# A change to a kernel

A Trainium2 kernel in raw Bass. Each change is traced through the code before it is run; then its result is given, and at the end why.

## The inputs

From the reference program:

~~~python
D_MODEL = 1024
BATCH = 1
SEQ = 256
DEPTH = 2
CHUNK = 64
MIX_WIDTH = D_MODEL
RWKV_HEADS = 8
RWKV_HEAD_DIM = 64
RWKV_WIDTH = RWKV_HEADS * RWKV_HEAD_DIM
DECAY_LORA = 64
ICL_LORA = 64
GATE_LORA = 128
RWKV_IN = 3 * RWKV_WIDTH + DECAY_LORA + ICL_LORA + GATE_LORA
RET_HEADS = 4
RET_QK_DIM = 64
RET_V_DIM = 128
RET_QK_WIDTH = RET_HEADS * RET_QK_DIM
RET_V_WIDTH = RET_HEADS * RET_V_DIM
RET_IN = 2 * RET_QK_WIDTH + 2 * RET_V_WIDTH
PROJ_WIDTH = RWKV_IN + RET_IN
D_FF = 2816
ROPE_BASE = 10000.0
NORM_EPS = 1e-6
LN_X_EPS = 64e-5
HEAD_DIM = 64
A_Q_HEADS = 8
A_KV_HEADS = 2
A_GROUP = A_Q_HEADS // A_KV_HEADS
WINDOW = 128
BLOCK = 128
ROPE_THETA = 500000.0
ROPE_DIM = HEAD_DIM // 4
A_WIDTH = A_Q_HEADS * HEAD_DIM
KV_WIDTH = A_KV_HEADS * HEAD_DIM
B_GROUPS = 8
B_GROUP_DIM = 64
B_WIDTH = B_GROUPS * B_GROUP_DIM
CHUNK_2 = 128
EVEN_IN_WIDTH = A_WIDTH + 2 * KV_WIDTH + 2 * B_WIDTH
EVEN_MIX_WIDTH = A_WIDTH + B_WIDTH
POOL_WINDOWS = (2, 4, 8, 16)
MEM_LEN = 256
def setup_inputs(seed=0):
    out = dict(first_inputs(seed))
    for name, value in second_inputs(seed + 1).items():
        if name != "x":
            out[name + "_2"] = value
    return out
def setup_inputs(seed=0):
    import zlib
    import numpy as np
    out = dict(_drawn_inputs(seed))
    spreads = {}
    factors = {'ln_x_b': 2.745,
     'l0_sinks_2': 8.0,
     'l0_sgu_ln_g_2': 2.97,
     'l0_sgu_ln_b_2': 8.0,
     'l1_ln3_b_2': 2.861}
    for name, (base, spread) in spreads.items():
        noise = np.random.default_rng([zlib.crc32(name.encode()), seed]).standard_normal(out[name].shape)
        drawn = base * np.exp(spread * noise) if base else spread * noise
        out[name] = __import__('jax').numpy.asarray(drawn.astype(out[name].dtype))
    for name, factor in factors.items():
        out[name] = (out[name] * factor).astype(out[name].dtype)
    return out
~~~

## The kernel

This version passes the check below. Parts that the changes do not touch are left out, as marked.

~~~python
from contextlib import ExitStack
import numpy as np
import concourse.bass as bass
from concourse import mybir
F32 = mybir.dt.float32
F32R = mybir.dt.float32r
BF16 = mybir.dt.bfloat16
I32 = mybir.dt.int32
ALU = mybir.AluOpType
ACT = mybir.ActivationFunctionType
AX = mybir.AxisListType
ds = bass.ds
P = 128
D = 1024
S = 256
# ... lines 16 to 119 left out
def both_blocks(nc, A, out):
    ctx = ExitStack()
    with ctx:
# ... lines 123 to 126 left out
        PS = ctx.enter_context(nc.psum_tensor("PS", [P, 8, 512], F32))
# ... lines 128 to 146 left out
        zero = sb("zero", [P, 512], BF16)
# ... lines 148 to 235 left out
        iota, before, ones = (rt_tab[:, c0:c0 + P] for c0 in (R_IOTA, R_BEFORE, R_ONE))
# ... lines 237 to 327 left out
        t_ready = sem("t_ready")
# ... lines 329 to 414 left out
        def _(sp):
# ... lines 416 to 503 left out
            for l in range(DEPTH):
                w = {n: A[f"l{l}_{n}_2"] for n in ("w_in", "w_out", "xq", "xkv", "xo", "e_gate", "e_up", "e_down")}
# ... lines 506 to 563 left out
        def _(pool):
# ... lines 565 to 568 left out
            with pool.Fori(0, DEPTH) as l:
# ... lines 570 to 573 left out
                for t in range(NT):
                    for lev in range(6):
                        for hf in range(2):
# ... lines 577 to 581 left out
                            else:
                                pool.wait_ge(q_psum, 24 * l + 12 * t + 2 * lev - 2 + hf + 1)
                                if lev == 1:
                                    pool.wait_ge(t_ready, 24 * l + 12 * t + hf + 1)
# ... lines 586 to 594 left out
        def _(act):
# ... lines 596 to 627 left out
            def experts(l):
# ... lines 629 to 654 left out
                for i in range(NR + 1):
                    if i < NR:
# ... lines 657 to 664 left out
                        for _ in range(6):
# ... lines 666 to 672 left out
                    else:
# ... lines 674 to 676 left out
                        for _ in range(3):
# ... lines 678 to 786 left out
            def split_chunks(count, width=512):
                nonlocal q
                for _ in range(count):
# ... lines 790 to 894 left out
        def _(dve):
            nc.vector.memset(zero[:], 0.0).then_inc(setup, 1)
# ... lines 897 to 971 left out
            with dve.Fori(0, DEPTH) as l:
# ... lines 973 to 1087 left out
                for t in range(NT):
# ... lines 1089 to 1096 left out
                    for lev in range(6):
                        for hf in range(2):
# ... lines 1099 to 1101 left out
                            if lev == 0:
# ... lines 1103 to 1106 left out
                                TTop(TT[:, hs], Aoff[:, hs], idb, ALU.add).then_inc(t_ready, 1)
# ... lines 1108 to 1119 left out
                            dve.wait_ge(t_ready, base - 1)
                            if lev < 5:
                                TTop(fl(TM), fl(TM), PS[:, 4 + hf, :], ALU.add)
                            TTop(fl(TT), fl(TT), PS[:, 6 + hf, :], ALU.add).then_inc(t_ready, 1)
# ... lines 1124 to 1183 left out
            def split_chunks(count, width=512):
                nonlocal q
                for _ in range(count):
# ... lines 1187 to 1311 left out
            def experts(l):
                t0 = 4 * TURNS_FFN + ND * TURNS_E * l
                t_end = t0 + ND * TURNS_E
                def fill(count):
                    if l == 0:
                        split_chunks(count)
# ... lines 1318 to 1419 left out
                for i in range(NR + 1):
# ... lines 1421 to 1424 left out
                                out_e(i - 2)
                            split_e()
                            if i == 1:
                                gated_e(0)
                            hidden_e(i - 1)
                        for c in range(6):
                            split_e()
                            if i == 0 and c == 1:
                                add(ND - 1)
                        if i:
                            split_e()
                            split_e()
                            gated_e(i)
                            split_e()
                            split_e()
                    else:
                        split_e()
                        out_e(i - 2)
                        hidden_e(i - 1)
                        for _ in range(3):
                            split_e()
                        out_e(i - 1)
                for t in range(NT):
                    dve.wait_ge(y_done, NT * l + t + 1)
                    own(TTop(x[:, t], x[:, t], acc[:, t * D:(t + 1) * D], ALU.add))
            turn_for_group(8, W0)
            turn_rows(9, memT)
            for l in range(DEPTH):
                n = 28 if l == 0 else 42
                r = 10 if l == 0 else 16
                if l == 0:
                    window_attention()
                    turn_for_group(10)
                    residual(n)
                    r = 11
                else:
                    split_chunks(6)
                    turn_for_group(15, S)
                    split_chunks(2, S)
                    for j in range(2):
                        dve.wait_ge(group_done, 40 + j + 1 + CR)
                        bs = slice(4 * j, 4 * j + 4)
                        src = PS[:, 2 * j:2 * j + 2, :].rearrange("p b (k s) -> p (b k) s", k=2)
                        TTop(mapT[:, bs], src, bc(pscale[:, bs], S), ALU.mult)
                        own(TTop(xTh[:, bs], src, bc(pscale[:, bs], S), ALU.mult))
                        TTop(xTl[:, bs], mapT[:, bs], xTh[:, bs].bitcast(F32), ALU.subtract).then_inc(group_out, 1)
                        split_chunks(1)
                    residual(n)
                    r = 16
                layer_norm(3 * l, RSQ * DEPTH + 2 + 3 * l)
                turn_for_group(r)
                split_chunks(6)
                memory_attention(l)
                if l == 0:
                    dve.wait_ge(mem_split, 1)
                    TTop(meml[:], memT, memh[:].bitcast(F32), ALU.subtract).then_inc(mem_split, 1)
                    dve.wait_ge(mem_split, 2)
                turn_for_group(r + 1)
                residual(n + 4)
                layer_norm(3 * l + 1, RSQ * DEPTH + 3 + 3 * l)
                if l == 0:
                    turn_for_group(r + 2)
                else:
                    dve.sem_inc(xn_ready, 1)
                    turn_split(r + 2)
                experts(l)
                layer_norm(3 * l + 2, RSQ * DEPTH + 4 + 3 * l, True)
                if l == 0:
                    turn_for_group(14)
        @block.tensor
        def _(pe):
            mm = nc.tensor.matmul
            pe.wait_ge(tab_in, 16)
            pe.wait_ge(setup, 3)
            for m in range(3):
                pe.sem_inc(used[m], 1)
            pe.sem_inc(chunk_used, 4)
            pe.sem_inc(group_done, CR)
            pe.sem_inc(group_out, CR)
            def keep_busy(rounds, bank=7):
# ... lines 1505 to 1510 stand in the diff
                    for n in range(4):
                        last = nc.tensor.transpose(PS[:, 4 + b, n * P:(n + 1) * P], src[:, n % 2, (2 * b + n // 2) * P:(2 * b + n // 2 + 1) * P], ident)
                    last.then_inc(xT_psum, 1)
                turned(r)
            def turned(r):
                pe.wait_ge(xT_act, 4 * r + 4)
                hold(pe, xT_dve, 4 * r + 4)
            def gate_up(turn, j):
                for m in range(2):
                    pe.wait_ge(lo_done[m], 2 * turn + j + 1 + CR)
                    if m == 0:
                        pe.wait_ge(hT_ready, 2 * turn + j + 1)
                    for k in range(KB):
                        out_, ks = PS[:, 4 + j, m * S:(m + 1) * S], slice(k * P, (k + 1) * P)
                        mm(out_, whi[:, m, ks], xTh[:, k, :], start=(k == 0), stop=False)
                        mm(out_, whi[:, m, ks], xTl[:, k, :], start=False, stop=False)
                        last = mm(out_, wlo[:, m, ks], xTh[:, k, :], start=False, stop=(k == KB - 1))
                    last.then_inc(used[m], 1)
            def down(turn, j, opens=None, ends=False):
                pe.wait_ge(lo_done[2], 2 * turn + j + 1 + CR)
                pe.wait_ge(hT_ready, 2 * turn + j + 1 + CR)
                if opens is not None:
                    pe.wait_ge(acc_free, opens)
                for t in range(NT):
                    ts = slice(t * P, (t + 1) * P)
                    for n in range(2):
                        out_, ns = PS[:, 2 * t + n, :], slice(n * 512, (n + 1) * 512)
                        mm(out_, hTh[:, j, ts], whi[:, 2, ns], start=(opens is not None), stop=False, skip_group_check=True)
                        mm(out_, hTh[:, j, ts], wlo[:, 2, ns], start=False, stop=False, skip_group_check=True)
                        last = mm(out_, hTl[:, j, ts], whi[:, 2, ns], start=False, stop=False, skip_group_check=True)
                    if ends and t == 0:
                        last.then_inc(tile_done, 1)
                last.then_inc(used[2], 1)
            def step(turn, j, opens=None):
                gate_up(turn + j, 1 - j)
                down(turn, j, opens)
            def ffn(t0):
                for b in range(4):
                    mm(PS[:, b, :], zero[:, 0:P], zero[:], start=True, stop=False, skip_group_check=True)
                gate_up(t0, 0)
                with pe.Fori(0, TURNS_FFN - 1) as g:
                    for j in range(2):
                        step(t0 + g, j)
                step(t0 + TURNS_FFN - 1, 0)
                down(t0 + TURNS_FFN - 1, 1, ends=True)
                keep_busy(5)
            def count(l):
                pe.wait_ge(routed, 5 * l + 1)
                for t in range(NT):
                    last = mm(PS[:, UB, 0:NE], ones, sel[:, t * NE:(t + 1) * NE], start=(t == 0), stop=(t == 1))
                last.then_inc(rt_psum, 1)
            def position(l):
                pe.wait_ge(routed, 5 * l + 2)
                mm(PS[:, UB, 32:32 + NE], before, selr[:, 0:NE], start=True, stop=True)
                mm(PS[:, UB, 32 + NE:32 + 2 * NE], ones, selr[:, 0:NE], start=True, stop=False)
                mm(PS[:, UB, 32 + NE:32 + 2 * NE], before, selr[:, NE:2 * NE], start=False, stop=True).then_inc(rt_psum, 1)
            def gather(l):
                pe.wait_ge(routed, 5 * l + 4)
                pe.wait_ge(routed, 5 * l + 3)
                mm(PS[:, UB, 64:64 + NE], zero[:, 0:P], zero[:, 0:NE], start=True, stop=False, skip_group_check=True)
                for i in range(NR):
                    for t in range(NT):
                        c = t * NE + ND + i
                        last = mm(PS[0:CAPS[i], UB, 64 + ND + i:65 + ND + i], pick[:, t, SLOT_AT[i]:SLOT_AT[i + 1]].bitcast(F32), wr[:, c:c + 1],
                                  start=False, stop=False, skip_group_check=True)
                last.then_inc(rt_psum, 1)
                for i in range(NR):
                    for t in range(NT):
                        c0 = i % 2 * S + t * P
                        last = nc.tensor.transpose(PS[0:CAPS[i], TURN_BANKS[i // 2], c0:c0 + P], pick[:, t, SLOT_AT[i]:SLOT_AT[i + 1]].bitcast(F32), ident)
                    if i % 2 or i == NR - 1:
                        last.then_inc(pickT_psum, 1)
                pe.wait_ge(xr_split, 2 * l + 2)
                for u in range(UNITS):
                    c0, c1 = GATHERS[u // 2 % 2]
                    if u < 6:
                        pe.wait_ge(pickT_ready, NR * l + 2 * u + 2)
                    elif u % 2 == 0:
                        pe.wait_ge(gat_hi, UNITS // 2 * l + (u - 6) // 2 + 1)
                    else:
# ... lines 1591 to 1599 left out
            def experts(l):
# ... lines 1601 to 1603 left out
                def up_or_gate(i, bank, first, count):
                    nonlocal n
                    C, c0 = CAPS[i], SLOT_AT[i]
                    for c in range(first, first + count):
                        pe.wait_ge(e_lo, NC * l + n + 1)
                        hi, lo = e_w(n)
                        for k in range(2):
                            kk_, ws = 2 * c + k, slice(k * 512, (k + 1) * 512)
                            mm(PS[0:C, bank, :], xgh[:, kk_, c0:c0 + C], hi[:, ws], start=(kk_ == 0), stop=False)
                            mm(PS[0:C, bank, :], xgh[:, kk_, c0:c0 + C], lo[:, ws], start=False, stop=False)
                            last = mm(PS[0:C, bank, :], xgl[:, kk_, c0:c0 + C], hi[:, ws], start=False, stop=(kk_ == KB - 1))
# ... lines 1615 to 1640 left out
                def scatter(i):
                    C = CAPS[i]
                    if i == 0:
                        pe.wait_ge(acc_free, (ND + 1) * (l + 1))
                        for b in range(4):
                            mm(PS[:, b, :], zero[:, 0:P], zero[:], start=True, stop=False, skip_group_check=True)
# ... lines 1647 to 1690 left out
                            mm(out_, of[0][:, k, ts], wlo[:, at[c], ws], start=False, stop=False)
                            last = mm(out_, of[1][:, k, ts], whi[:, at[c], ws], start=False, stop=(k == KB - 1))
                    last.then_inc(chunk_used, 1)
                group_end(n4)
            def mix_at(n):
                return tuple((4 * n + c) % 3 for c in range(4))
            keep_busy(3)
            with pe.Fori(0, DEPTH) as l:
                turn_rows(4 * l)
                ffn(2 * TURNS_FFN * l)
                turn_rows(4 * l + 1)
                for n in range(8):
                    group(10 * l + n, 10 * l + n, 10 * l + n, n % 2, GW, mix_at(n))
                    if n == 3:
                        pe.wait_ge(lora_act, 2 * l + 2)
                        pe.wait_ge(shifted, l + 1)
                        for b in range(2):
                            for t in range(NT):
                                last = nc.tensor.transpose(PS[:, 4, (2 * b + t) * P:(2 * b + t + 1) * P], proj[:, t, 1536 + b * P:1536 + (b + 1) * P], ident)
                        last.then_inc(lT_psum, 1)
                    if n == 4:
                        pe.wait_ge(lT_ready, l + 1)
                        pe.wait_ge(param_in, 160 * l + 160)
                        for t in range(NT):
                            ts = slice(t * P, (t + 1) * P)
                            mm(PS[:, 6 + t, :], lT[0:64, 0, ts], WL[0:64], start=True, stop=True)
                            last = mm(PS[:, 4 + t, :], lT[64:128, 0, ts], WL[64:128], start=True, stop=True)
                        last.then_inc(lora_out, 1)
                    if n == 5:
                        pe.wait_ge(z_ready, 2 * l + 2)
                        for t in range(NT):
                            last = mm(PS[:, 6 + t, :], lT[:, 1, t * P:(t + 1) * P], GL, start=True, stop=True)
                        last.then_inc(gate_psum, 1)
                        pe.wait_ge(sig_ready, 2 * l + 1)
                        for t in range(NT):
                            last = mm(PS[:, 4 + t, :], tab[:, T_CUMI:T_CUMI + P], sw[:, t], start=True, stop=True)
                        last.then_inc(cumi_psum, 1)
                    if n == 6:
                        pe.wait_ge(g_ready, l + 1)
                        for t in range(NT):
                            mm(PS[:, 6 + t, :], tab[:, T_CUMX:T_CUMX + P], sw[:, t], start=True, stop=True)
                        pe.wait_ge(exp_ready, 2 * l + 1)
                        for t in range(NT):
                            for q in range(4):
                                c0 = (4 * t + q) * 2
                                last = mm(PS[:, 4, c0:c0 + 2], sw[:, t, q * P:(q + 1) * P], tab[:, T_TOT:T_TOT + 2], start=True, stop=True)
                        last.then_inc(cumx_psum, 1)
                pe.wait_ge(qk_rot, 2 * l + 2)
                pe.wait_ge(exp_ready, 2 * l + 2)
                for q in range(4):
                    for t in range(NT):
                        n = 2 * q + t
                        last = nc.tensor.transpose(PS[:, 4 + n // 4, (n % 4) * P:(n % 4 + 1) * P],
                                                   qk[:, t, 2 * q:2 * q + 2, :].rearrange("p h n -> p (h n)"), ident)
                last.then_inc(qkT_psum, 1)
                pe.wait_ge(qkT_ready, l + 1)
                pe.wait_ge(group_out, 10 * l + 8 + CR)
                def scores(h):
                    b, q = 64 * (h % 2), h // 2
                    if h >= 2:
                        pe.wait_ge(ret_p, 4 * l + h - 1)
                    mm(PS[:, 6 + h % 2, 0:S], qkT[b:b + 64, 2 + q, 0, :], qkT[b:b + 64, q, :, :].rearrange("p t n -> p (t n)"), start=True, stop=True)
                    mm(PS[:, 6 + h % 2, S:S + P], qkT[b:b + 64, 2 + q, 1, :], qkT[b:b + 64, q, 1, :], start=True, stop=True).then_inc(ret_s, 1)
                def values(h):
                    pe.wait_ge(ret_p, 4 * l + h + 1)
                    v = [proj[:, t, VCOL + h * P:VCOL + (h + 1) * P] for t in range(NT)]
                    o = [PS[:, t, h * P:(h + 1) * P] for t in range(NT)]
                    mm(o[0], PT[:, h % 2, 0:P], v[0], start=True, stop=True)
                    mm(o[1], PT[:, h % 2, P:2 * P], v[0], start=True, stop=False)
                    return mm(o[1], PT[:, h % 2, 2 * P:3 * P], v[1], start=False, stop=True)
                scores(0)
                scores(1)
                values(0)
                scores(2)
                values(1)
                scores(3)
                values(2)
                values(3).then_inc(ret_o, 1)
                pe.wait_ge(ret_oc, l + 1)
                pe.wait_ge(ret_p, 4 * l + 4)
# ... lines 1771 to 1776 stand in the diff
                        qs = slice(q * P, (q + 1) * P)
                        nc.tensor.transpose(PS[:, q // 2, (q % 2) * 256:(q % 2) * 256 + P], tl[:, 0, t, qs], ident)
                        nc.tensor.transpose(PS[:, q // 2, (q % 2) * 256 + P:(q % 2) * 256 + 256], tl[:, 3, t, qs], ident)
                        nc.tensor.transpose(PS[:, 2, qs], tl[:, 1, t, qs], ident)
                        last = nc.tensor.transpose(PS[:, 3, qs], tl[:, 2, t, qs], ident)
                    last.then_inc(tr_psum, 1)
                    pe.wait_ge(tr_act, 2 * l + t + 1)
                    pe.wait_ge(tr_dve, 2 * l + t + 1)
                    for h in range(RH):
                        b, q = 64 * (h % 2), h // 2
                        if h >= 4:
                            pe.wait_ge(L_ready, 16 * l + 8 * t + h - 3)
                        mm(PS[:, 4 + h % 4, 0:256], BT[b:b + 64, q, :], ART[b:b + 64, q, :], start=True, stop=True)
                        mm(PS[:, 4 + h % 4, 256:512], KT[b:b + 64, q, :], ART[b:b + 64, q, :], start=True, stop=True).then_inc(L_psum, 1)
                    v = [proj[:, t, 2 * RW + h * RN:2 * RW + (h + 1) * RN] for h in range(RH)]
                    for h in range(RH):
                        pe.wait_ge(L_ready, 16 * l + 8 * t + h + 1)
                        last = mm(PS[:, 0, h * RN:(h + 1) * RN], Lm[:, h, 256:384], v[h], start=True, stop=True)
                    last.then_inc(av_psum, 1)
                    for lev in range(6):
                        for hf in range(2):
                            base = 24 * l + 12 * t + 2 * lev + hf
                            pe.wait_ge(aoff_ready, base + 1)
                            if lev:
                                pe.wait_ge(t_ready, base - 1)
                                if lev > 1:
                                    pe.wait_ge(q_ready, 20 * l + 10 * t + 2 * (lev - 2) + hf + 1)
                            for h in range(4 * hf, 4 * hf + 4):
                                last = mm(PS[:, 2 + hf, (h % 4) * P:(h % 4 + 1) * P], Aoff[:, h], TM[:, h] if lev else ident, start=True, stop=True)
                            last.then_inc(q_psum, 1)
                        if lev == 0:
                            continue
                        for hf in range(2):
                            pe.wait_ge(q_ready, 20 * l + 10 * t + 2 * (lev - 1) + hf + 1)
                            for h in range(4 * hf, 4 * hf + 4):
                                hs = slice((h % 4) * P, (h % 4 + 1) * P)
                                if lev < 5:
# ... lines 1814 to 1819 stand in the diff
                        last = mm(PS[b:b + 64, 1, q * P:(q + 1) * P], tl[:, 0, t, h * RN:(h + 1) * RN], TT[:, h], start=True, stop=True)
                    last.then_inc(gT_psum, 1)
                    pe.wait_ge(av_ready, 2 * l + t + 1)
                    for hf in range(2):
                        ch = 2 * t + hf
                        rows = slice(64 * hf, 64 * hf + 64)
                        if hf == 0:
                            for h in range(RH):
                                last = mm(PS[:, 2, h * RN:(h + 1) * RN], TT[:, h], AV[:, h * RN:(h + 1) * RN],
# ... lines 1829 to 1839 stand in the diff
                        for q in range(4):
                            qs = slice(q * P, (q + 1) * P)
                            mm(PS[:, 3, qs], tl[rows, 1, t, qs], U[rows, qs], start=True, stop=False)
                            last = mm(PS[:, 3, qs], tl[rows, 2, t, qs], proj[rows, t, 2 * RW + q * P:2 * RW + (q + 1) * P], start=False, stop=True)
                        last.then_inc(z_psum, 1)
                    for h in range(RH):
                        b, q = 64 * (h % 2), h // 2
                        hs = slice(h * RN, (h + 1) * RN)
                        mm(PS[:, 1, hs], Lm[:, h, 128:256], U[:, hs], start=(h == 0), stop=False, skip_group_check=True)
                        mm(PS[:, 1, hs], Lm[:, h, 384:512], v[h], start=False, stop=False, skip_group_check=True)
                    for q in range(4):
                        for hf in range(2):
                            ch = 2 * t + hf
                            if ch:
                                last = mm(PS[64 * hf:64 * hf + 64, 1, q * P:(q + 1) * P], ART[:, q, P + 64 * hf:P + 64 * hf + 64],
                                          Zs[:, ch - 1, q, :], start=False, stop=False, skip_group_check=True)
                    last.then_inc(y_psum, 1)
                keep_busy(5)
                turn_rows(4 * l + 2)
                for j in range(2):
                    group(10 * l + 8 + j, 10 * l + 8 + j, 10 * l + 8 + j, j, 512, mix_at(8 + j))
                keep_busy(4)
                turn_rows(4 * l + 3)
                ffn(2 * TURNS_FFN * l + TURNS_FFN)
            n4 = 10 * DEPTH
            ns = 10 * DEPTH
            def group2(n, width, of=(xTh, xTl)):
                nonlocal n4, ns
                group(n, n4, ns, n % 2, width, of=of)
                n4, ns = n4 + 1, ns + 1
            def memory_values(n):
                nonlocal n4
                slot = n % 2
                pe.wait_ge(group_out, n + 1)
                for c in range(4):
                    pe.wait_ge(chunk_in[c], 16 * n4 + 16)
                    w = chunk_raw(c, 2, 512)
                    for t in range(NT):
                        for i in range(2):
                            last = mm(PS[:, 2 * slot + t, :], memT[:, 2 * c + i, t * P:(t + 1) * P], w[:, i, :],
                                      start=(c == 0 and i == 0), stop=(c == 3 and i == 1))
                    last.then_inc(chunk_used, 1)
                group_end(n4)
                n4 += 1
            def group_turned(n, split, of=(xTh, xTl)):
                nonlocal n4, ns
                slot = n % 2
                pe.wait_ge(group_out, n + 1)
                for c in range(4):
                    if split:
                        pe.wait_ge(chunk_lo, 4 * ns + c + 1 + 4)
                    else:
                        pe.wait_ge(chunk_in[c], 16 * n4 + 16)
                    w = chunk_raw(c, 2, 512)
                    for f in range(4):
                        out_ = PS[:, 2 * slot + f // 2, (f % 2) * S:(f % 2 + 1) * S]
                        for i in range(2):
                            k, ws = 2 * c + i, slice(i * 512 + f * P, i * 512 + (f + 1) * P)
                            opens, closes = k == 0 and f % 2 == 0, k == KB - 1
                            if split:
                                mm(out_, whi[:, SPLIT_AT[c], ws], of[0][:, k, :], start=opens, stop=False, skip_group_check=True)
                                mm(out_, whi[:, SPLIT_AT[c], ws], of[1][:, k, :], start=False, stop=False, skip_group_check=True)
                                last = mm(out_, wlo[:, SPLIT_AT[c], ws], of[0][:, k, :], start=False, stop=closes, skip_group_check=True)
                            else:
                                last = mm(out_, w[:, i, f * P:(f + 1) * P], memT[:, k, :], start=opens, stop=closes, skip_group_check=True)
                    last.then_inc(chunk_used, 1)
                group_end(n4)
                n4 += 1
                ns += split
            turn_rows(8, x)
            pe.wait_ge(par2_in, 192)
            turn_rows(9, mem)
            for l in range(DEPTH):
                n = 20 if l == 0 else 38
                for j in range(4 if l == 0 else 2):
                    group2(n + j, W0 if l == 0 else 512)
                n += 4 if l == 0 else 2
                if l == 0:
                    for j in range(2):
                        group_turned(n + j, False)
# ... lines 1920 to 2037 left out
                if l == 0:
# ... lines 2039 to 2042 left out
                    count(l)
# ... lines 2044 to 2047 left out
                else:
                    keep_busy(4)
                    count(l)
# ... lines 2051 to 2076 left out
~~~

## The check

Each version is built for the chip and then run in the instruction-level simulator with its race detector on. The run must end, and the outputs must be finite and agree with the reference within bounds. A version can fail by a data race, a semaphore race, a deadlock, NaN or inf, wrong values, a read of memory that it has not written, or a refusal by the build. The simulator fills memory that was never written with NaN and refuses most reads of bytes that still belong to an earlier tile. The race detector takes semaphore waits and drains, with what follows from them, as order. Queue order serves between TensorE's matmuls and transposes, except in the row-tile case below; on another engine it does not order a compute instruction's write after an earlier compute instruction's read, whatever the distance. It also counts as data races, when nothing orders them, two engines on one PSUM bank and 32-partition quadrant, reads included; two matmuls from different row tiles of one tiling mode into one bank and quadrant; and two Pool instructions in which different Q7 cores both read or both write the same 16 partitions, the cores being counted from each operand's start partition. A wait on an engine's compute instruction covers its earlier compute instructions. Most reads of SBUF or PSUM bytes last written under another tensor's name are refused, padding included.

## Change 1, to the kernel above

~~~diff
--- before.py
+++ after.py
@@ -1505,6 +1505,9 @@
                 with pe.Fori(0, rounds):
                     for _ in range(8):
                         mm(PS[:, bank, :], zero[:, 0:P], zero[:], start=True, stop=True)
+            def warm(count, bank=5):
+                for _ in range(count):
+                    mm(PS[:, bank, :], zero[:, 0:P], zero[:], start=True, stop=True)
             def turn_rows(r, src=xn):
                 pe.wait_ge(xn_ready, r + 1)
                 for b in range(4):
@@ -1771,6 +1774,7 @@
                 pe.wait_ge(tilde, l + 1)
                 for t in range(NT):
                     if t:
+                        warm(3)
                         pe.wait_ge(y_ready, 2 * l + t)
                         pe.wait_ge(z_state, 3 * l + 2)
                     for q in range(4):
@@ -1814,6 +1818,8 @@
                                     mm(PS[:, 4 + hf, hs], TT[:, h], QM[:, h], start=True, stop=True)
                                 last = mm(PS[:, 6 + hf, hs], QM[:, h], TT[:, h], start=True, stop=True)
                             last.then_inc(t_psum, 1)
+                    pe.wait_ge(t_ready, 24 * l + 12 * t + 11)
+                    warm(3)
                     pe.wait_ge(t_ready, 24 * l + 12 * t + 12)
                     for h in range(RH):
                         b, q = 64 * (h % 2), h // 2
@@ -1829,11 +1835,13 @@
                                           start=(h == 0), stop=False, skip_group_check=True)
                             pe.wait_ge(gT_ready, 2 * l + t + 1)
                         if ch:
+                            warm(4)
                             pe.wait_ge(z_state, 3 * l + ch)
                             for q in range(4):
                                 last = mm(PS[rows, 2, q * P:(q + 1) * P], tl[:, 3, t, q * P + 64 * hf:q * P + 64 * hf + 64],
                                           Zs[:, ch - 1, q, :], start=False, stop=False, skip_group_check=True)
                         last.then_inc(u_psum, 1)
+                        warm(3)
                         pe.wait_ge(u_ready, 4 * l + ch + 1)
                         if ch == 3:
                             break
~~~

### Trace

1. The hunks, in order.
 - `warm(count, bank=5)` is defined: K=128 bf16 matmuls of `zero` into `PS[:, 5, :]`, all partitions, 512 fp32 columns, `start=True, stop=True`, with no increment.
 - `warm(3)` for t=1, ahead of the `y_ready` wait.
 - After the level loop, a new wait on `t_ready` for 24l+12t+11, then `warm(3)`, then the old wait for +12.
 - In the chunk loop, `warm(4)` ahead of the `z_state` wait when `ch` is nonzero, and `warm(3)` between the `u_psum` increment and the `u_ready` wait.

2. Operands. `zero` is `[P, 512]` BF16, written by `nc.vector.memset(zero[:], 0.0).then_inc(setup, 1)`. PE runs `pe.wait_ge(setup, 3)` before everything and `keep_busy` already reads the same slices. The output is 512 fp32 in one bank, the limit the Trainium skill's PSUM page gives. `warm` neither assigns nor returns `last`, so `last.then_inc(u_psum, 1)` still marks the chunk's real matmul. Legal.

3. Who uses bank 5 before the level loop? In the t-loop, scores go to `PS[:, 4 + h % 4, ...]`, so h=1 and h=5 use bank 5. PE waits `L_ready` for each of the eight heads before its `Lm` product. The levels then write `PS[:, 4 + hf, hs]`, bank 5 for hf=1, for lev 1 to 4 (`if lev < 5` on the DVE side). Any older reader of bank 5 already had to be ordered before the existing level-1 writes, and every `warm` stands later on PE than those for t=0.

4. Second site: is `t_ready` +11 early enough? Take l=0, t=0. Level 0 gives counts 1 and 2 (hf 0, 1); level 1 gives 3 and 4; level 4 gives 9 and 10; level 5 gives 11 and 12. Bank 5 is last read at lev=4, hf=1 by `TTop(fl(TM), fl(TM), PS[:, 4 + hf, :], ALU.add)`. That instruction carries no increment, but the next DVE one, the TT add, brings the count to 10. Count 11 belongs to lev=5, hf=0, later on DVE, and a wait on an engine's compute instruction covers its earlier compute instructions. While `warm` runs, DVE may be in lev=5, hf=1, which reads `PS[:, 6 + hf, :]`, bank 7. No shared bank. For l=1, t=1 the base is 36, so 47 and 48; the same margin holds.

5. Can the new wait hang or be met by the wrong increment? Count 11 needs the lev=5, hf=0 product, whose `last.then_inc(t_psum, 1)` PE has already issued, and the old code waits for 12 next. The printed increments of `t_ready` are both DVE's, in one order; nothing printed clears it. Lines 1108 to 1119 are left out, but the passing DVE and PE waits use the same count scheme, in which `base - 1` is the same half's previous level. Closed.

6. Chunk loop, t=0. ch=0: U in bank 2, then `warm(3)`, then `u_ready`. Z goes to bank 3. ch=1: `warm(4)` before `z_state` 3l+1, further accumulation into bank 2, then `warm(3)`. Does `start=True` damage an open group? The clear covers one 2 KiB bank by the Trainium skill's PSUM page. The open sums are in bank 2, and later bank 1; bank 5 has no open group, since its products used start and stop together. At t=1, ch=2 and ch=3 repeat this; ch=3 runs `warm(3)`, waits, and breaks. Nothing else printed uses bank 5 here: gT and y are in bank 1, av in bank 0.

7. First site, t=1: after `y_psum` of t=0, consumers of y work on bank 1. Bank 5 has held only warm output since count 10. The next transposes go to banks 0 to 3, and the next scores reopen bank 5 with `start=True`.

8. Row tiles: h=1 and h=5 both have b=64, K=64, so bank 5 gets one row tile in that mode. `warm` uses the whole array, another mode, so it is not the clash of different row tiles of one mode. MATMULs start and complete in program order by the Trainium skill's TensorE page, so these PE writes are ordered.

9. After t=1: `keep_busy(5)` uses bank 7, `turn_rows` overwrites banks 4 to 7 from PE, and its readers wait on `xT_psum`, ACT directly and DVE through `xT_act`, and `xT_psum` follows the last `warm` in the queue. No stale zeros or collision result. In the next l, bank 5 is again consumed through `qkT_ready` before the scores.

10. Weighing: no fault was found. The riskiest access is the `warm(3)` into bank 5 just after the levels; `pe.wait_ge(t_ready, 24 * l + 12 * t + 11)` closes it, being past count 10. What remains is an unprinted DVE or ACT use of bank 5 during the chunk phase, for which the printed lines show no producer. The forecast is a pass.

Verdict before the run: it passes the check (chance of passing: 92 in 100).

### Result

The version passed the check. It also gave the right result on a Trainium2 chip.

## Why change 1 passed

A near version failed with a data race:

~~~text
PsumBankConflict: PSUM bank conflict (core 0): DVE READ(PS) and the earlier PE WRITE(PS) both use PSUM bank 7, partitions 0-31, and nothing orders them: the earlier instruction is PE instruction #2017 and engine DVE is only synchronized with PE instructions through #2014.
Prior Instruction I-10273 :  PE Matmult out=[dt.float32@PS_set+3584:[[4096, 128], [1, 512]]] in=[dt.bfloat16@zero_set:[[512, 128], [1, 512]], dt.bfloat16@zero_set:[[512, 128], [1, 128]]] start_tensor_calc=True stop_tensor_calc=True tile_size=(128, 128) tile_position=(0, 0) 
[cut]
~~~

From that version to this one:

~~~diff
--- before.py
+++ after.py
@@ -1506,7 +1506,7 @@
                     for _ in range(8):
                         mm(PS[:, bank, :], zero[:, 0:P], zero[:], start=True, stop=True)
-            def warm(count):
+            def warm(count, bank=5):
                 for _ in range(count):
-                    mm(PS[:, 7, :], zero[:, 0:P], zero[:], start=True, stop=True)
+                    mm(PS[:, bank, :], zero[:, 0:P], zero[:], start=True, stop=True)
             def turn_rows(r, src=xn):
                 pe.wait_ge(xn_ready, r + 1)
~~~

The riskiest place is the `warm(3)` that follows the wait on `t_ready` for 24l+12t+11. At count 11 the lev=5, hf=1 add may still be outstanding on DVE, and `TTop(fl(TT), fl(TT), PS[:, 6 + hf, :], ALU.add)` reads bank 7 there. The default `bank=5` keeps the warm matmuls off it. Bank 5's last level read is the lev=4, hf=1 add into `TM`, which precedes the `TT` add that brings `t_ready` to 10, so the wait for 11 covers it.

The near version wrote `PS[:, 7, :]` from the same helper. Its message names a DVE read and a PE write of bank 7 with `zero` as both operands, and says DVE was synchronized with PE only through an earlier instruction. The warm matmuls carry no increment, so no wait on DVE can cover them directly. The call site is likely this one: #2017 is three past #2014, as many as `warm(3)` issues, and the lev=5, hf=1 add reads bank 7. The printed part of the message does not name the DVE line.

The deciding rule is the check's, and the Trainium skill's PSUM page agrees: two engines must not use one bank and quadrant at once. On the chip such a clash raises `PSUM_COLLISION`. This version also gave the right result on a chip.

The trace in hindsight. The forecast was right. Step 4 decided it: it put the last bank 5 read before count 10 and saw that DVE may still read bank 7 during the warm matmuls, which is the bank the near version hit. Recounted for l=0, t=0, lev=4 gives 9 and 10 and lev=5 gives 11 and 12, as stated; base 36 for l=1, t=1 gives 47 and 48. Steps 5, 6 and 10 leaned on left-out lines: the DVE lines before the level adds, and DVE or ACT code in the chunk phase. The pass settles the doubt in step 10 about an unprinted use of bank 5 there for this build.

To carry over. When filler matmuls without an increment are added behind a partial wait, list which PSUM banks the other engines may still read or write at that count, and check that the filler's bank had its last such access before it and is next read or written by them only behind waits or drains that order that access after the filler, such as a wait, direct or through another engine, on a later counted matmul or transpose of PE.
